# Expert phase with mixed 64-row and 128-row blocks: semaphore accounting for the hidden-layer PSUM results

A Trainium2 kernel in raw Bass, reviewed for correctness before it was run.

## The reference

~~~python
import math
import jax, jax.numpy as jnp
from jax import lax
import numpy as np
D_MODEL = 1024
BATCH = 1
SEQ = 2048
DEPTH = 1
MIX_W = 256
N_BRANCH = 4
CONV_A = 3
SC_HEADS = 4
POOL_WINDOWS = (2, 4, 8, 16)
POOL_GROUPS = len(POOL_WINDOWS)
POOL_GC = MIX_W // POOL_GROUPS
S5_GROUP_CH = 16
S5_GROUPS = MIX_W // S5_GROUP_CH
S5_STATE = 64
S5_EIG_CLIP = -1e-4
LRU_HEADS = 4
LRU_HD = MIX_W // LRU_HEADS
LRU_CONV = 4
LRU_C = 8.0
COLS_A = 3 * MIX_W
COLS_B = MIX_W
COLS_C = MIX_W
COLS_D = 2 * MIX_W
IN_COLS = COLS_A + COLS_B + COLS_C + COLS_D
N_GROUPS = 4
EXP_PER_GROUP = 8
N_EXPERTS = N_GROUPS * EXP_PER_GROUP
TOP_K = 2
D_EXPERT = 512
MOE_BLOCK = 128
EPS = 1e-6
kernel_name = "hybrid_gated_conv_pool_s5_rglru_hmoe"
def rms_norm(x, g):
    x32 = x.astype(jnp.float32)
    y = x32 * lax.rsqrt(jnp.mean(x32 * x32, axis=-1, keepdims=True) + EPS) * g.astype(jnp.float32)
    return y.astype(x.dtype)
def causal_dwconv(u, w):
    k_taps = w.shape[0]
    s = u.shape[1]
    up = jnp.pad(u, ((0, 0), (k_taps - 1, 0), (0, 0)))
    y = up[:, 0:s] * w[0]
    for k in range(1, k_taps):
        y = y + up[:, k:k + s] * w[k]
    return y
def linear_scan(a, b):
    def op(c1, c2):
        a1, b1 = c1
        a2, b2 = c2
        return a1 * a2, a2 * b1 + b2
    _, h = lax.associative_scan(op, (a, b), axis=1)
    return h
def short_conv_mixer(bg, cg, xv, conv_w):
    return bg * causal_dwconv(cg * xv, conv_w)
def pool_mixer(u, pool_w, pool_b, pool_scale):
    bn, s, _ = u.shape
    u32 = u.astype(jnp.float32)
    cs = jnp.cumsum(u32, axis=1)
    t = jnp.arange(s)
    outs = []
    for gi, w in enumerate(POOL_WINDOWS):
        c = cs[..., gi * POOL_GC:(gi + 1) * POOL_GC]
        prev = jnp.pad(c, ((0, 0), (w, 0), (0, 0)))[:, :s]
        cnt = jnp.minimum(t + 1, w).astype(jnp.float32)[None, :, None]
        outs.append((c - prev) / cnt)
    pooled = jnp.concatenate(outs, axis=-1) - u32
    pg = pooled.reshape(bn, s, POOL_GROUPS, POOL_GC)
    y = jnp.einsum('bsgc,gcd->bsgd', pg, pool_w.astype(jnp.float32)) + pool_b.astype(jnp.float32)
    return (y.reshape(bn, s, MIX_W) * pool_scale.astype(jnp.float32)).astype(u.dtype)
def s5_mixer(u, lam_re, lam_im, log_step, b_re, b_im, c_re, c_im, d, glu_w, glu_b):
    bn, s, _ = u.shape
    u32 = u.astype(jnp.float32)
    ug = u32.reshape(bn, s, S5_GROUPS, S5_GROUP_CH)
    lam = lax.complex(jnp.minimum(lam_re.astype(jnp.float32), S5_EIG_CLIP), lam_im.astype(jnp.float32))
    step = jnp.exp(log_step.astype(jnp.float32))[:, None]
    a_bar = jnp.exp(lam * step)
    coef = (a_bar - 1.0) / lam
    b_bar = coef[..., None] * lax.complex(b_re.astype(jnp.float32), b_im.astype(jnp.float32))
    bu = lax.complex(jnp.einsum('bsgh,gph->bsgp', ug, jnp.real(b_bar)),
                     jnp.einsum('bsgh,gph->bsgp', ug, jnp.imag(b_bar)))
    h = linear_scan(jnp.broadcast_to(a_bar, bu.shape), bu)
    y = (jnp.einsum('bsgp,ghp->bsgh', jnp.real(h), c_re.astype(jnp.float32))
         - jnp.einsum('bsgp,ghp->bsgh', jnp.imag(h), c_im.astype(jnp.float32)))
    y = y.reshape(bn, s, MIX_W) + d.astype(jnp.float32) * u32
    y = jax.nn.gelu(y)
    y = y * jax.nn.sigmoid(y @ glu_w.astype(jnp.float32) + glu_b.astype(jnp.float32))
    return y.astype(u.dtype)
def rglru_mixer(xb, gate_in, conv_w, conv_b, wa, ba, wx, bx, lam):
    bn, s, _ = xb.shape
    xc = (causal_dwconv(xb, conv_w) + conv_b).astype(jnp.float32)
    xh = xc.reshape(bn, s, LRU_HEADS, LRU_HD)
    r = jax.nn.sigmoid(jnp.einsum('bshc,hcd->bshd', xh, wa.astype(jnp.float32)) + ba.astype(jnp.float32)).reshape(bn, s, MIX_W)
    i = jax.nn.sigmoid(jnp.einsum('bshc,hcd->bshd', xh, wx.astype(jnp.float32)) + bx.astype(jnp.float32)).reshape(bn, s, MIX_W)
    log_a = -LRU_C * r * jax.nn.softplus(-lam.astype(jnp.float32))
    a = jnp.exp(log_a)
    mult = jnp.sqrt(-jnp.expm1(2.0 * log_a))
    h = linear_scan(a, mult * (i * xc))
    return (h * jax.nn.gelu(gate_in.astype(jnp.float32))).astype(xb.dtype)
def hybrid_mixer(xn, w_in, conv_a_w, pool_w, pool_b, pool_scale,
                 s5_lambda_re, s5_lambda_im, s5_log_step, s5_b_re, s5_b_im, s5_c_re, s5_c_im, s5_d, s5_glu_w, s5_glu_b,
                 lru_conv_w, lru_conv_b, lru_wa, lru_ba, lru_wx, lru_bx, lru_lambda,
                 merge_gate_w, merge_gate_b, branch_w, w_out):
    bn, s, d = xn.shape
    proj = xn @ w_in
    o0 = 0
    a_b = proj[..., o0:o0 + MIX_W]; a_c = proj[..., o0 + MIX_W:o0 + 2 * MIX_W]; a_x = proj[..., o0 + 2 * MIX_W:o0 + 3 * MIX_W]
    o1 = COLS_A
    p_u = proj[..., o1:o1 + COLS_B]
    o2 = o1 + COLS_B
    s_u = proj[..., o2:o2 + COLS_C]
    o3 = o2 + COLS_C
    l_x = proj[..., o3:o3 + MIX_W]; l_g = proj[..., o3 + MIX_W:o3 + 2 * MIX_W]
    ya = short_conv_mixer(a_b, a_c, a_x, conv_a_w)
    yb = pool_mixer(p_u, pool_w, pool_b, pool_scale)
    yc = s5_mixer(s_u, s5_lambda_re, s5_lambda_im, s5_log_step, s5_b_re, s5_b_im, s5_c_re, s5_c_im, s5_d, s5_glu_w, s5_glu_b)
    yd = rglru_mixer(l_x, l_g, lru_conv_w, lru_conv_b, lru_wa, lru_ba, lru_wx, lru_bx, lru_lambda)
    ys = jnp.stack([ya, yb, yc, yd], axis=2)
    branch = jnp.einsum('bskw,kwd->bskd', ys, branch_w)
    gates = jax.nn.sigmoid(xn @ merge_gate_w + merge_gate_b).reshape(bn, s, N_BRANCH, d)
    merged = jnp.sum(gates * branch, axis=2)
    return merged @ w_out
def hier_moe(xn, rg_w, rg_b, re_w, re_b, w1, w3, w2):
    bn, s, d = xn.shape
    x = xn.reshape(-1, d)
    t_tok = x.shape[0]
    x32 = x.astype(jnp.float32)
    g_prob = jax.nn.softmax(x32 @ rg_w.astype(jnp.float32) + rg_b.astype(jnp.float32), axis=-1)
    g_val, g_idx = lax.top_k(g_prob, 1)
    e_logits = (x32 @ re_w.astype(jnp.float32) + re_b.astype(jnp.float32)).reshape(t_tok, N_GROUPS, EXP_PER_GROUP)
    sel = jnp.take_along_axis(e_logits, g_idx[:, :, None], axis=1)[:, 0]
    e_val, e_idx = lax.top_k(sel, TOP_K)
    weights = jax.nn.softmax(e_val, axis=-1) * g_val
    expert_ids = g_idx * EXP_PER_GROUP + e_idx
    tk = t_tok * TOP_K
    flat_e = expert_ids.reshape(-1).astype(jnp.int32)
    flat_w = weights.reshape(-1)
    flat_tok = jnp.repeat(jnp.arange(t_tok, dtype=jnp.int32), TOP_K)
    order = jnp.argsort(flat_e)
    se = flat_e[order]
    counts = jnp.bincount(flat_e, length=N_EXPERTS)
    padded = ((counts + MOE_BLOCK - 1) // MOE_BLOCK) * MOE_BLOCK
    pad_end = jnp.cumsum(padded)
    pad_start = pad_end - padded
    start = jnp.cumsum(counts) - counts
    rank = jnp.arange(tk, dtype=jnp.int32) - start[se]
    dest = pad_start[se] + rank
    n_rows = (-(-tk // MOE_BLOCK)) * MOE_BLOCK + N_EXPERTS * MOE_BLOCK
    n_blocks = n_rows // MOE_BLOCK
    buf_tok = jnp.zeros((n_rows,), jnp.int32).at[dest].set(flat_tok[order])
    buf_w = jnp.zeros((n_rows,), jnp.float32).at[dest].set(flat_w[order])
    block_e = jnp.minimum(jnp.searchsorted(pad_end, jnp.arange(n_blocks) * MOE_BLOCK, side='right'), N_EXPERTS - 1)
    xs = x[buf_tok].reshape(n_blocks, MOE_BLOCK, d)
    def expert_block(args):
        xb, e = args
        h = jax.nn.silu(xb @ w1[e]) * (xb @ w3[e])
        return h @ w2[e]
    ys = lax.map(expert_block, (xs, block_e)).reshape(n_rows, d).astype(jnp.float32) * buf_w[:, None]
    out = jnp.zeros((t_tok, d), jnp.float32).at[buf_tok].add(ys)
    return out.reshape(bn, s, d).astype(xn.dtype)
def setup_inputs(seed: int = 0) -> dict:
    key = jax.random.key(seed)
    ks = iter(jax.random.split(key, 64))
    L, D, W = DEPTH, D_MODEL, MIX_W
    def nrm(shape, scale):
        return jax.random.normal(next(ks), shape, jnp.float32) * scale
    def unif(shape, lo, hi):
        return jax.random.uniform(next(ks), shape, jnp.float32, lo, hi)
    x = nrm((BATCH, SEQ, D), 1.0)
    norm1_g = 1.0 + nrm((L, D), 0.02)
    w_in = nrm((L, D, IN_COLS), D ** -0.5)
    conv_a_w = nrm((L, CONV_A, W), CONV_A ** -0.5)
    pool_w = nrm((L, POOL_GROUPS, POOL_GC, POOL_GC), POOL_GC ** -0.5)
    pool_b = nrm((L, POOL_GROUPS, POOL_GC), 0.01)
    pool_scale = 1.0 + nrm((L, W), 0.02)
    s5_lambda_re = -0.5 + nrm((L, S5_GROUPS, S5_STATE), 0.01)
    s5_lambda_im = math.pi * jnp.broadcast_to(jnp.arange(S5_STATE, dtype=jnp.float32), (L, S5_GROUPS, S5_STATE)) + nrm((L, S5_GROUPS, S5_STATE), 0.01)
    s5_log_step = unif((L, S5_GROUPS), math.log(1e-3), math.log(1e-1))
    s5_b_re = nrm((L, S5_GROUPS, S5_STATE, S5_GROUP_CH), (2.0 * S5_GROUP_CH) ** -0.5)
    s5_b_im = nrm((L, S5_GROUPS, S5_STATE, S5_GROUP_CH), (2.0 * S5_GROUP_CH) ** -0.5)
    s5_c_re = nrm((L, S5_GROUPS, S5_GROUP_CH, S5_STATE), 0.5)
    s5_c_im = nrm((L, S5_GROUPS, S5_GROUP_CH, S5_STATE), 0.5)
    s5_d = nrm((L, W), 0.5)
    s5_glu_w = nrm((L, W, W), W ** -0.5)
    s5_glu_b = nrm((L, W), 0.01)
    lru_conv_w = nrm((L, LRU_CONV, W), LRU_CONV ** -0.5)
    lru_conv_b = nrm((L, W), 0.01)
    lru_wa = nrm((L, LRU_HEADS, LRU_HD, LRU_HD), LRU_HD ** -0.5)
    lru_ba = nrm((L, LRU_HEADS, LRU_HD), 0.01)
    lru_wx = nrm((L, LRU_HEADS, LRU_HD, LRU_HD), LRU_HD ** -0.5)
    lru_bx = nrm((L, LRU_HEADS, LRU_HD), 0.01)
    a0 = unif((L, W), 0.9, 0.999) ** (1.0 / LRU_C)
    lru_lambda = jnp.log(a0) - jnp.log1p(-a0)
    merge_gate_w = nrm((L, D, N_BRANCH * D), D ** -0.5)
    merge_gate_b = nrm((L, N_BRANCH * D), 0.01)
    branch_w = nrm((L, N_BRANCH, W, D), W ** -0.5)
    w_out = nrm((L, D, D), D ** -0.5)
    norm2_g = 1.0 + nrm((L, D), 0.02)
    router_group_w = nrm((L, D, N_GROUPS), D ** -0.5)
    router_group_b = nrm((L, N_GROUPS), 0.01)
    router_expert_w = nrm((L, D, N_EXPERTS), D ** -0.5)
    router_expert_b = nrm((L, N_EXPERTS), 0.01)
    expert_w1 = nrm((L, N_EXPERTS, D, D_EXPERT), D ** -0.5)
    expert_w3 = nrm((L, N_EXPERTS, D, D_EXPERT), D ** -0.5)
    expert_w2 = nrm((L, N_EXPERTS, D_EXPERT, D), D_EXPERT ** -0.5)
    final_norm_g = 1.0 + nrm((D,), 0.02)
    return {
        "x": x, "norm1_g": norm1_g, "w_in": w_in, "conv_a_w": conv_a_w,
        "pool_w": pool_w, "pool_b": pool_b, "pool_scale": pool_scale,
        "s5_lambda_re": s5_lambda_re, "s5_lambda_im": s5_lambda_im, "s5_log_step": s5_log_step,
        "s5_b_re": s5_b_re, "s5_b_im": s5_b_im, "s5_c_re": s5_c_re, "s5_c_im": s5_c_im,
        "s5_d": s5_d, "s5_glu_w": s5_glu_w, "s5_glu_b": s5_glu_b,
        "lru_conv_w": lru_conv_w, "lru_conv_b": lru_conv_b, "lru_wa": lru_wa, "lru_ba": lru_ba,
        "lru_wx": lru_wx, "lru_bx": lru_bx, "lru_lambda": lru_lambda,
        "merge_gate_w": merge_gate_w, "merge_gate_b": merge_gate_b, "branch_w": branch_w, "w_out": w_out,
        "norm2_g": norm2_g, "router_group_w": router_group_w, "router_group_b": router_group_b,
        "router_expert_w": router_expert_w, "router_expert_b": router_expert_b,
        "expert_w1": expert_w1, "expert_w3": expert_w3, "expert_w2": expert_w2,
        "final_norm_g": final_norm_g,
    }
def reference(x, norm1_g, w_in, conv_a_w, pool_w, pool_b, pool_scale,
              s5_lambda_re, s5_lambda_im, s5_log_step, s5_b_re, s5_b_im, s5_c_re, s5_c_im,
              s5_d, s5_glu_w, s5_glu_b, lru_conv_w, lru_conv_b, lru_wa, lru_ba, lru_wx, lru_bx, lru_lambda,
              merge_gate_w, merge_gate_b, branch_w, w_out, norm2_g,
              router_group_w, router_group_b, router_expert_w, router_expert_b,
              expert_w1, expert_w3, expert_w2, final_norm_g):
    h = x
    for l in range(DEPTH):
        xn = rms_norm(h, norm1_g[l])
        h = h + hybrid_mixer(xn, w_in[l], conv_a_w[l], pool_w[l], pool_b[l], pool_scale[l],
                             s5_lambda_re[l], s5_lambda_im[l], s5_log_step[l], s5_b_re[l], s5_b_im[l],
                             s5_c_re[l], s5_c_im[l], s5_d[l], s5_glu_w[l], s5_glu_b[l],
                             lru_conv_w[l], lru_conv_b[l], lru_wa[l], lru_ba[l], lru_wx[l], lru_bx[l], lru_lambda[l],
                             merge_gate_w[l], merge_gate_b[l], branch_w[l], w_out[l])
        xn = rms_norm(h, norm2_g[l])
        h = h + hier_moe(xn, router_group_w[l], router_group_b[l], router_expert_w[l], router_expert_b[l],
                         expert_w1[l], expert_w3[l], expert_w2[l])
    return rms_norm(h, final_norm_g)
_drawn_inputs = setup_inputs
def setup_inputs(seed=0):
    import zlib
    import numpy as np
    out = dict(_drawn_inputs(seed))
    spreads = {}
    factors = {'pool_b': 4.077,
     'pool_scale': 3.086,
     's5_lambda_re': 64.0,
     's5_glu_b': 64.0,
     'lru_ba': 57.208,
     'lru_bx': 61.257,
     'merge_gate_b': 6.692,
     'router_group_b': 13.586,
     'router_expert_b': 14.796,
     'final_norm_g': 7.197,
     's5_lambda_im': 3.225,
     's5_log_step': 3.409,
     's5_b_re': 4.188,
     's5_b_im': 3.875,
     's5_c_re': 4.076,
     's5_c_im': 3.955,
     's5_glu_w': 4.44,
     'lru_conv_b': 3.62,
     'norm2_g': 3.028}
    for name, (base, spread) in spreads.items():
        noise = np.random.default_rng([zlib.crc32(name.encode()), seed]).standard_normal(out[name].shape)
        drawn = base * np.exp(spread * noise) if base else spread * noise
        out[name] = __import__('jax').numpy.asarray(drawn.astype(out[name].dtype))
    for name, factor in factors.items():
        out[name] = (out[name] * factor).astype(out[name].dtype)
    return out
~~~

## The kernel before

This version deadlocked:

~~~text
DeadlockException: Deadlock detected!
simulate(): machine quiescent with 10 timeline(s) still parked — deadlock:
  core 0 I-4534: parked on SemWait { wait: SyncWait { sync_type: semaphore, id: 107, ant_name: Some("w2_high"), wait_mode: sem_ge_reg, wait_value: None, wait_reg: Some("Pool_tmp_4531") }, receive_overhead_ns: 35 }
  core 0 I-4536: parked on DeviceAcquire { device: Engine { engine: Pool, component: WAIT_STAGE }, role: OTHER, parts: DeviceParts { mask: 65535, mode: 0 } }
  core 0 I-4890: parked on SemWait { wait: SyncWait { sync_type: semaphore, id: 133, ant_name: Some("h_split"), wait_mode: sem_ge_reg, wait_value: None, wait_reg: Some("PE_tmp_4781") }, receive_overhead_ns: 12 }
  core 0 I-5082: parked on SemWait { wait: SyncWait { sync_type: semaphore, id: 131, ant_name: Some("h_turned"), wait_mode: sem_ge_reg, wait_value: None, wait_reg: Some("Activation_tmp_5079") }, receive_overhead_ns: 8 }
  core 0 I-5084: parked on DeviceAcquire { device: Engine { engine: Activation, component: WAIT_STAGE }, role: OTHER, parts: DeviceParts { mask: 65535, mode: 0 } }
  core 0 I-5086: parked on DeviceAcquire { device: Engine { engine: Activation, component: WAIT_STAGE }, role: OTHER, parts: DeviceParts { mask: 65535, mode: 0 } }
  core 0 I-5400: parked on SemWait { wait: SyncWait { sync_type: semaphore, id: 127, ant_name: Some("h_psum"), wait_mode: sem_ge_reg, wait_value: None, wait_reg: Some("DVE_tmp_5397") }, receive_overhead_ns: 7 }
[cut]
~~~

Parts that the change does not touch are left out, as marked.

~~~python
import math
from contextlib import ExitStack
import concourse.bass as bass
from concourse import mybir
F32 = mybir.dt.float32
F32R = mybir.dt.float32r
I32 = mybir.dt.int32
U32 = mybir.dt.uint32
ALU = mybir.AluOpType
ACT = mybir.ActivationFunctionType
AX = mybir.AxisListType
ds = bass.ds
P = 128
T = 2048
D = 1024
KD = D // P
TT = T // P
W = 256
NF = 14
NBR = 4
G, EPG = 4, 8
E = G * EPG
DE = 512
FE = DE // P
R = G + E
HB = P // 2
NSTEP = (T - P) // HB
NB = 94
EPS = 1e-6
GELU_C = 0.044715
GELU_S = math.sqrt(2.0 / math.pi)
MAGIC = 12582912.0
# ... lines 33 to 74 left out
def mix_branches(nc, io, dram, held_sems):
    CT = 512
    CH = T // CT
    TC = CT // P
    NS = 8
    MAXW = 16
    FIRST_F = [8, 9]
    SLOT_F = [10, 11, 12, 13, 6, 7, 2, 0, 4, 3, 1, 5]
    DVE_STEPS = 108
    with ExitStack() as ctx:
        def sb(name, shape, dt=F32):
            return ctx.enter_context(nc.sbuf_tensor(name, shape, dt))
        def sem(name):
            held_sems.append(nc.alloc_semaphore(name))
            return held_sems[-1]
        ps = [ctx.enter_context(nc.psum_tensor(f"mixps{i}", [P, CT], F32)) for i in range(8)]
# ... lines 91 to 99 left out
        PRE = KD + len(FIRST_F)
# ... lines 101 to 103 left out
        NW = 7
# ... lines 105 to 111 left out
        BT = [sb(f"BT{i}", [P, 2, P]) for i in range(2)]
# ... lines 113 to 118 left out
        LCB, PB, PSC, SD, GB, BA, BX, LAM = range(8)
# ... lines 120 to 153 left out
        F_ORDER = FIRST_F + SLOT_F
# ... lines 155 to 170 left out
        GPER, BPER = gr.per, br.per
        def held(eng, value):
            return value if isinstance(value, int) else eng.snap(value)
        GLU_EARLY = KD
# ... lines 175 to 194 left out
        DVE_TABS = 4
        TAB_STEPS = 6 * (CT.bit_length() - 1)
# ... lines 197 to 306 left out
        def _(act):
# ... lines 308 to 326 left out
            DST = {0: bgcg[:, 0], 1: bgcg[:, 1], 2: bgcg[:, 2], 3: bgcg[:, 3],
# ... lines 328 to 479 left out
        def _(dve):
# ... lines 481 to 598 left out
            def trip(c, last):
# ... lines 600 to 653 left out
                def pool_mix():
                    dve.wait_ge(ys_out[1], 16 * c + 16)
                    H = MAXW - 1
                    N = CT + H
# ... lines 658 to 744 left out
def merge_branches(nc, io, dram, logits, done_sems):
    TM = 512
    TRIPS = T // TM
    MT = TM // P
    RSQ = 14
    NORM_STEPS = 1 + RSQ
    STEP_DVE = NBR - 1
    TRIP_DVE = KD * STEP_DVE + MT * NORM_STEPS
    WK = KD + 2
    PIECE = 4
    PIECES = (KD + 2 * NBR) // PIECE
    SU = NBR
    assert PIECES == MT == 4
    with ExitStack() as ctx:
        def sb(name, shape, dt=F32):
            return ctx.enter_context(nc.sbuf_tensor(name, shape, dt))
        def sem(name):
            return ctx.enter_context(nc.semaphore(name))
        ps = [ctx.enter_context(nc.psum_tensor(f"mrgps{i}", [P, 512], F32)) for i in range(5)]
# ... lines 764 to 779 left out
        FILL = (NB + E) * HB // (TRIPS * KD)
        zeros = sb("zeros", [FILL // 2, 256])
        zeros_set, zeros_out = sem("zeros_set"), sem("zeros_out")
        GPER = BPER = KD * SU + 2 * MT
# ... lines 784 to 1054 left out
def route(nc, logits, table, pos, wts, ends, wt):
    with ExitStack() as ctx:
        def sb(name, shape, dt=F32):
            return ctx.enter_context(nc.sbuf_tensor(name, shape, dt))
        def sem(name):
            return ctx.enter_context(nc.semaphore(name))
        rank_ps, tot_ps, tab_ps = (ctx.enter_context(nc.psum_tensor(f"rtps{i}", [P, 512], F32)) for i in range(3))
        NBT = table.shape[1]
        RANKS = 4096
# ... lines 1064 to 1080 left out
        V, U = sb("V", [P, TT, 2, P], F32R), sb("U", [P, TT, 2, NBT], F32R)
# ... lines 1082 to 1156 left out
            TTc(dd[:], m2[:], m1[:], ALU.subtract).then_inc(d2_ready, 1)
            first_hot(oh[1][:], em[:], m2[:], io_e[:], E, eq[:], ei[:, :, 1])
            TTc(hot[:], oh[0][:], oh[1][:], ALU.add).then_inc(hot_ready, 1)
            dve.wait_ge(e2_done, 1)
            s.link(dve.tensor_scalar(gsum[:], dd[:], 1.0, None, ALU.add))
            s.link(dve.reciprocal(gsum[:], gsum[:]))
            s.link(TTc(gsum[:], gsum[:], gval[:], ALU.mult))
            s.mark(dve.tensor_copy(wts[:, :, 0], gsum[:]))
            s.mark(TTc(wts[:, :, 1], gsum[:], dd[:], ALU.mult))
            dve.wait_ge(ranks, 1)
            s.link(dve.tensor_copy(tot[:].rearrange("p t e -> p (t e)"), tot_ps[:]))
            s.link(dve.memset(cum[:, 0], 0.0))
            for i in range(1, TT):
                s.link(TTc(cum[:, i], cum[:, i - 1], tot[:, i - 1], ALU.add))
            s.link(TTc(cnt[:], cum[:, TT - 1], tot[:, TT - 1], ALU.add))
            s.link(TTc(big[:], cnt[:].unsqueeze(2).to_broadcast([P, E, NSTEP]), io_over[:].unsqueeze(1).to_broadcast([P, E, NSTEP]), ALU.is_gt))
            s.link(dve.tensor_reduce(nb[:], big[:], AX.X, ALU.add))
            s.link(dve.tensor_scalar(nb[:], nb[:], 1.0, None, ALU.add))
            s.link(dve.memset(e1[:], 1.0))
            s.link(dve.tensor_tensor_scan(nbi[:], e1[:], nb[:], 0.0, ALU.mult, ALU.add))
            s.mark(dve.memset(ends[:, 0:1], 0))
            s.mark(dve.tensor_copy(ends[:, 1:E + 1], nbi[:]))
            s.link(dve.tensor_scalar(nbe[:], nbi[:], -1.0, float(RANKS), ALU.add, ALU.mult))
            s.link(TTc(off[:].rearrange("p t e -> p (t e)"), rank_ps[:], cum[:].rearrange("p t e -> p (t e)"), ALU.add))
            s.link(TTc(off[:], off[:], row(nbe[:], E), ALU.add))
            for k in range(2):
                s.link(TTc(eq[:], oh[k][:], off[:], ALU.mult))
                s.link(dve.tensor_reduce(posf[:, :, k], eq[:], AX.X, ALU.add))
            s.link(dve.tensor_copy(pos[:], posf[:]))
            s.mark(dve.tensor_scalar(posb[:], pos[:], RANKS.bit_length() - 1, None, ALU.logical_shift_right))
            s.mark(dve.tensor_scalar(posq[:], pos[:], HB.bit_length() - 1, RANKS // HB - 1, ALU.logical_shift_right, ALU.bitwise_and))
            s.link(dve.tensor_scalar(poss[:], pos[:], RANKS - 1, None, ALU.bitwise_and))
            s.mark(dve.tensor_copy(blkf[:], posb[:]))
            s.mark(dve.tensor_copy(backf[:], posq[:]))
            s.link(dve.tensor_copy(slotf[:], poss[:]))
            s.link(dve.tensor_scalar(backf[:], backf[:], -1.0, 0.0, ALU.add, ALU.max))
            s.link(dve.scalar_tensor_tensor(backm[:], backf[:], 1.0, backf[:], ALU.min, ALU.add))
            s.link(TTc(blkf[:], blkf[:], backf[:], ALU.subtract))
            s.link(dve.scalar_tensor_tensor(slotf[:], backm[:], -float(HB), slotf[:], ALU.mult, ALU.add))
            s.link(TTc(ei[:], ei[:], blkf[:], ALU.add))
            s.link(dve.scalar_tensor_tensor(posf[:], ei[:], float(HB), slotf[:], ALU.mult, ALU.add))
            s.mark(dve.tensor_copy(pos[:], posf[:]))
            for k in range(2):
                s.mark(TTc(V[:, :, k], row(io_s[:], P), bc(slotf[:, :, k], P), ALU.is_equal))
                s.link(TTc(U[:, :, k], row(io_b[:], NBT), bc(blkf[:, :, k], NBT), ALU.is_equal))
                s.link(TTc(U[:, :, k], U[:, :, k].bitcast(F32), bc(io_tok[:], NBT), ALU.mult))
                dve.sem_inc(uv_ready, 1)
            dve.wait_ge(tab_ready, 1)
            s.link(dve.tensor_copy(table[:], tab_ps[:, 0:NBT]))
class ExpertWeights:
    def __init__(self, ctx, nc, io):
        def sb(name, shape, dt):
            return ctx.enter_context(nc.sbuf_tensor(name, shape, dt))
        def sem(name):
            return ctx.enter_context(nc.semaphore(name))
        self.io = io
        self.raw13, self.hi13, self.lo13 = (sb(f"w13_{n}", [P, 4, KD * P * 2], dt) for n, dt in (("raw", F32), ("hi", F32R), ("lo", F32R)))
        self.raw2, self.hi2, self.lo2 = (sb(f"w2_{n}", [P, FE, D], dt) for n, dt in (("raw", F32), ("hi", F32R), ("lo", F32R)))
        self.in13, self.in2 = [sem(f"w13_in{i}") for i in range(4)], sem("w2_in")
        self.last13, self.last2 = self.lo13, self.lo2
        self.high13, self.split13, self.high2, self.split2 = sem("w13_high"), sem("w13_split"), sem("w2_high"), sem("w2_split")
    def load13(self, eng, e, i):
        name, q = ("expert_w1", "expert_w3")[i // 2], KD * P // 2 * (i % 2)
        src = self.io[name][0, ds(e, 1), q:q + KD * P // 2, :].rearrange("o (k p) n -> p (o k) n", p=P)
        eng.dma_start(self.raw13[:, i].rearrange("p (k n) -> p k n", n=DE), src).then_inc(self.in13[i], 16)
    def load2(self, eng, e):
        eng.dma_start(self.raw2[:], self.io["expert_w2"][0, ds(e, 1)].rearrange("o (k p) n -> p (o k) n", p=P)).then_inc(self.in2, 16)
    def write_high13(self, act, e, i):
        act.wait_ge(self.in13[i], e * 16 + 16)
        act.activation(self.hi13[:, i], self.raw13[:, i], ACT.Copy).then_inc(self.high13, 1)
    def write_high2(self, act, e):
        act.wait_ge(self.in2, e * 16 + 16)
        for f in range(FE):
            act.activation(self.hi2[:, f], self.raw2[:, f], ACT.Copy).then_inc(self.high2, 1)
    def write_low13(self, eng, e, i):
        eng.wait_ge(self.high13, e * 4 + (i + 1))
        eng.tensor_tensor(self.lo13[:, i], self.raw13[:, i], self.hi13[:, i].bitcast(F32), ALU.subtract).then_inc(self.split13, 1)
    def write_low2(self, eng, e):
        for f in range(FE):
            eng.wait_ge(self.high2, e * 4 + (f + 1))
            eng.tensor_tensor(self.lo2[:, f], self.raw2[:, f], self.hi2[:, f].bitcast(F32), ALU.subtract).then_inc(self.split2, 1)
def run_experts(nc, dram, table, ends, wt):
    HC = 256
    with ExitStack() as ctx:
        def sb(name, shape, dt=F32):
            return ctx.enter_context(nc.sbuf_tensor(name, shape, dt))
        def sem(name):
            return ctx.enter_context(nc.semaphore(name))
        ps = [ctx.enter_context(nc.psum_tensor(f"exps{i}", [P, 512], F32)) for i in range(8)]
        tbank, gate_ps, up_ps, tail_ps, ybank = ps[0:2], ps[2], ps[3:5], ps[5], ps[6:8]
        hbank, half_ps = (tail_ps, gate_ps), (up_ps[0], up_ps[1])
        xg = sb("xg", [P, D])
        x_hi, x_lo = sb("xT_hi", [P, KD, P], F32R), sb("xT_lo", [P, KD, P], F32R)
        xT = sb("xT_half", [P, KD, HB])
        idx = sb("idx", [P, 1], I32)
        th, gg, hg = sb("th", [P, DE]), sb("gg", [P, DE]), sb("hg", [P, 2, HC])
        h_hi, h_lo = sb("hT_hi", [P, FE, P], F32R), sb("hT_lo", [P, FE, P], F32R)
        hT = sb("hT_half", [P, FE, HB])
        up_row = sb("up_rows", [HB, 2, HC])
        ysb = sb("ysb", [P, 2, 512])
        ident = sb("x_ident", [P, P])
        idz, idn = sem("x_ident_zero"), sem("x_ident_set")
        idx_set, gathered, turned, x_high, x_split = sem("idx_set"), sem("gathered"), sem("x_turned"), sem("x_high"), sem("x_split")
        h_ps, tanh_d, gate_d, gated = sem("h_psum"), sem("h_tanh"), sem("h_gate"), sem("h_gated")
        h_turned, h_high, h_split = sem("h_turned"), sem("h_high"), sem("h_split")
        y_ps, y_free, y_out = sem("y_psum"), sem("y_read"), [sem(f"y_out{i}") for i in range(2)]
        up_set, x_plain, raw_read, half_tanh_d, half_gate_d = sem("up_rows_set"), sem("x_plain"), sem("raw_read"), sem("half_tanh"), sem("half_gate")
        passed = sem("x_passed")
        block = ctx.enter_context(nc.Block())
        def over_blocks(eng, half_block, block_of):
            def expert(e, split):
                b0 = eng.value_load(ends[0:1, ds(e, 1)], min_val=0, max_val=NB - 1)
                b1 = eng.value_load(ends[0:1, ds(e + 1, 1)], min_val=1, max_val=NB - 1)
                last = eng.snap(b1 - 1)
                with eng.If(b0 < last):
                    with eng.Fori(b0, last) as g:
                        half_block(g, e)
                block_of(last, e, split)
            with eng.Fori(0, E - 1) as e:
                expert(e, True)
            expert(E - 1, False)
        @block.sync
        def _(sp):
            sp.sem_inc(raw_read, 3)
            with sp.Fori(0, E - 1) as e:
                blocks = sp.value_load(ends[0:1, ds(e + 1, 1)], min_val=1, max_val=NB - 1)
                for i in range(4):
                    sp.wait_ge(wt.split13, e * 4 + (i + 1))
                    if i == 0:
                        sp.sem_inc(passed, 1)
                        sp.wait_ge(raw_read, blocks * 2)
                        sp.sem_inc(passed, 1)
                    wt.load13(sp, e + 1, i)
                sp.wait_ge(wt.split2, e * 4 + 4)
                sp.sem_inc(passed, 1)
                sp.wait_ge(raw_read, blocks * 2 + 1)
                sp.sem_inc(passed, 1)
                wt.load2(sp, e + 1)
        @block.gpsimd
        def _(pool):
            def gather(g):
                pool.wait_ge(turned, g * 2 + 2)
                pool.sem_inc(passed, 1)
                pool.tensor_copy(idx[:], table[:, ds(g, 1)]).then_inc(idx_set, 1)
                pool.wait_ge(idx_set, g + 1)
                pool.sem_inc(passed, 1)
                pool.indirect_dma_start(xg[:], None, dram["xn"], bass.IndirectOffsetOnAxis(idx[:], 0)).then_inc(gathered, 16)
            def half_block(g, e):
                gather(g + 2)
            def one(g, e, split):
                gather(g + 2)
                if split:
                    wt.write_low2(pool, pool.snap(e + 1))
            gather(0)
            pool.memset(ident[:], 0.0).then_inc(idz, 1)
            pool.wait_ge(idz, 1)
            pool.affine_select(out=ident[:], in_=ident[:], compare_op=ALU.not_equal, fill=1.0, base=0,
                               pattern=[[-1, P]], channel_multiplier=1).then_inc(idn, 1)
            gather(1)
            over_blocks(pool, half_block, one)
            total = pool.value_load(ends[0:1, E:E + 1], min_val=1, max_val=NB - 1)
            pool.wait_ge(gathered, total * 16 + 32)
            pool.sem_inc(passed, 1)
        @block.tensor
        def _(pe):
            def turn_x(g, h):
                if h == 0:
                    pe.wait_ge(gathered, g * 16 + 16)
                for k in range(4):
                    last = pe.transpose(tbank[h][:, k * P:(k + 1) * P], xg[:, (4 * h + k) * P:(4 * h + k + 1) * P], ident[:])
                last.then_inc(turned, 1)
            def turn_h(g, j):
                pe.wait_ge(gated, g * 2 + (j + 4))
                for c in range(2):
                    last = pe.transpose(hbank[j][:, c * P:(c + 1) * P], hg[:, j, c * P:(c + 1) * P], ident[:])
                last.then_inc(h_turned, 1)
            def expand(g, e4):
                pe.wait_ge(x_split, g * 2 + 2)
                for bank, w, first, n in ((gate_ps, 0, 0, DE), (up_ps[0], 1, 0, HC), (up_ps[1], 1, HC, HC)):
                    for k in range(KD):
                        if k % 4 == 0:
                            pe.wait_ge(wt.split13, e4 + (2 * w + k // 4 + 1))
                        cols = slice(k % 4 * DE + first, k % 4 * DE + first + n)
                        for i, (x, weights) in enumerate(((x_hi, wt.hi13), (x_hi, wt.lo13), (x_lo, wt.hi13))):
                            last = pe.matmul(bank[:, 0:n], x[:, k], weights[:, 2 * w + k // 4, cols],
                                             start=(k + i == 0), stop=(k == KD - 1 and i == 2))
                    last.then_inc(h_ps, 1)
            def contract(g, f):
                if f % 2 == 0:
                    pe.wait_ge(h_split, g * 2 + (f // 2 + 2))
                for c in range(2):
                    if f == 0:
                        pe.wait_ge(y_free, g * 2 + (c + 2))
                    for i, (x, weights) in enumerate(((h_hi, wt.hi2), (h_hi, wt.lo2), (h_lo, wt.hi2))):
                        last = pe.matmul(ybank[c][:], x[:, f], weights[:, f, c * 512:(c + 1) * 512],
                                         start=(f + i == 0), stop=(f == FE - 1 and i == 2))
                    if f == FE - 1:
                        last.then_inc(y_ps, 1)
            def half_expand(g, e1):
                pe.wait_ge(x_plain, g * 2 + 2)
                for j in range(2):
                    for k in range(KD):
                        cols = slice(k % 4 * DE + j * HC, k % 4 * DE + (j + 1) * HC)
                        for w in range(2):
                            if j == 0 and k % 4 == 0:
                                pe.wait_ge(wt.in13[2 * w + k // 4], e1 * 16)
                            last = pe.matmul(half_ps[j][w * HB:(w + 1) * HB, 0:HC], xT[:, k], wt.raw13[:, 2 * w + k // 4, cols],
                                             start=(k == 0), stop=(k == KD - 1))
                    last.then_inc(h_ps, 1)
            def half_contract(g, f, e1):
                if f == 0:
                    pe.wait_ge(y_free, g * 2 + 3)
                    pe.wait_ge(wt.in2, e1 * 16)
                if f % 2 == 0:
                    pe.wait_ge(h_split, g * 2 + (f // 2 + 2))
                for c in range(2):
                    last = pe.matmul(ybank[0][c * HB:(c + 1) * HB, :], hT[:, f], wt.raw2[:, f, c * 512:(c + 1) * 512],
                                     start=(f == 0), stop=(f == FE - 1))
                    if f == FE - 1:
                        last.then_inc(y_ps, 1)
            def half_block(g, e1):
                half_expand(g, e1)
                turn_h(g, 0)
                turn_x(g + 1, 0)
                turn_x(g + 1, 1)
                for f in range(FE):
                    if f == 1:
                        turn_h(g, 1)
                    half_contract(g, f, e1)
            def one(g, e4):
                expand(g, e4)
                turn_h(g, 0)
                turn_x(g + 1, 0)
                turn_x(g + 1, 1)
                pe.wait_ge(wt.split2, e4 + 4)
                for f in range(FE):
                    if f == 1:
                        turn_h(g, 1)
                    contract(g, f)
            pe.sem_inc(turned, 2)
            pe.sem_inc(h_ps, 2)
            pe.sem_inc(h_turned, 1)
            pe.sem_inc(y_ps, 1)
            pe.wait_ge(idn, 1)
            turn_x(0, 0)
            turn_x(0, 1)
            with pe.Fori(0, E) as e:
                b0 = pe.value_load(ends[0:1, ds(e, 1)], min_val=0, max_val=NB - 1)
                b1 = pe.value_load(ends[0:1, ds(e + 1, 1)], min_val=1, max_val=NB - 1)
                e4, e1 = pe.snap(e * 4), pe.snap(e + 1)
                final = pe.snap(b1 - 1)
                with pe.If(b0 < final):
                    with pe.Fori(b0, final) as g:
                        half_block(g, e1)
                one(final, e4)
        @block.scalar
        def _(act):
            act.sem_inc(y_free, 3)
            act.sem_inc(h_high, 1)
            for n in range(2):
                act.sem_inc(y_out[n], 16)
            def high_x(g, h):
                act.wait_ge(turned, g * 2 + (h + 3))
                act.activation(x_hi[:, 4 * h:4 * h + 4].rearrange("p k t -> p (k t)"), tbank[h][:], ACT.Copy).then_inc(x_high, 1)
            def tanh(g):
                act.wait_ge(h_ps, g * 3 + 3)
                act.activation(th[:], gate_ps[:], ACT.Tanh, scale=0.5).then_inc(tanh_d, 1)
            def high_h(g, j):
                act.wait_ge(h_turned, g * 2 + (j + 2))
                act.activation(h_hi[:, 2 * j:2 * j + 2].rearrange("p f t -> p (f t)"), hbank[j][:, 0:HC], ACT.Copy).then_inc(h_high, 1)
            def half_tanh(g, j):
                act.wait_ge(h_ps, g * 3 + (j + 3))
                act.activation(th[0:HB, j * HC:(j + 1) * HC], half_ps[j][0:HB, 0:HC], ACT.Tanh, scale=0.5).then_inc(half_tanh_d, 1)
                act.activation(up_row[:, j], half_ps[j][HB:P, 0:HC], ACT.Copy).then_inc(up_set, 1)
            def half_h(g, j):
                act.wait_ge(h_turned, g * 2 + (j + 2))
                act.activation(hT[:, 2 * j:2 * j + 2], hbank[j][:, 0:HC].rearrange("p (f t) -> p f t", t=P)[:, :, 0:HB],
                               ACT.Copy).then_inc(h_split, 1)
            def half_block(g, e):
                half_tanh(g, 0)
                half_tanh(g, 1)
                act.sem_inc(raw_read, 1)
                half_h(g, 0)
                high_x(g + 1, 0)
                high_x(g + 1, 1)
                half_h(g, 1)
                act.sem_inc(h_high, 2)
                act.sem_inc(tanh_d, 1)
                act.wait_ge(y_ps, g * 2 + 3)
                act.sem_inc(raw_read, 1)
                for n in range(2):
                    act.wait_ge(y_out[n], g * 16 + 16)
                act.activation(ysb[:, 0], ybank[0][:], ACT.Copy, scale=0.5).then_inc(y_free, 1)
                act.sem_inc(y_free, 1)
                act.wait_ge(y_free, g * 2 + 5)
                for n in range(2):
                    act.dma_start(dram["y"][ds(act.snap(g + e) * HB, HB), n * 512:(n + 1) * 512], ysb[n * HB:(n + 1) * HB, 0]).then_inc(y_out[n], 16)
            def one(g, e, split):
                nxt = act.snap(e + 1) if split else None
                tanh(g)
                if nxt is not None:
                    for i in range(2):
                        wt.write_high13(act, nxt, i)
                act.sem_inc(raw_read, 2)
                act.sem_inc(half_tanh_d, 2)
                act.sem_inc(up_set, 2)
                high_h(g, 0)
                high_x(g + 1, 0)
                high_x(g + 1, 1)
                high_h(g, 1)
                if nxt is not None:
                    for i in range(2, 4):
                        wt.write_high13(act, nxt, i)
                for n in range(2):
                    act.wait_ge(y_ps, g * 2 + (n + 2))
                    act.wait_ge(y_out[n], g * 16 + 16)
                    act.activation(ysb[:, n], ybank[n][:], ACT.Copy, scale=0.5).then_inc(y_free, 1)
                    act.wait_ge(y_free, g * 2 + (n + 4))
                    act.dma_start(dram["y"][ds(act.snap(g + e) * HB, P), n * 512:(n + 1) * 512], ysb[:, n]).then_inc(y_out[n], 16)
                if nxt is not None:
                    wt.write_high2(act, nxt)
            high_x(0, 0)
            high_x(0, 1)
            over_blocks(act, half_block, one)
            total = act.value_load(ends[0:1, E:E + 1], min_val=1, max_val=NB - 1)
            for n in range(2):
                act.wait_ge(y_out[n], total * 16 + 16)
            act.sem_inc(passed, 1)
        @block.vector
        def _(dve):
            dve.memset(hg[:], 0.0).then_inc(gated, 1)
            dve.wait_ge(gated, 1)
            dve.sem_inc(gated, 2)
            dve.sem_inc(h_split, 1)
            def gate(g):
                dve.wait_ge(tanh_d, g + 1)
                dve.scalar_tensor_tensor(gg[:], th[:], 1.0, gate_ps[:], ALU.add, ALU.mult).then_inc(gate_d, 1)
            def gate_up(g, j):
                dve.wait_ge(gate_d, g + 1)
                dve.wait_ge(h_ps, g * 3 + (j + 4))
                dve.tensor_tensor(hg[:, j], gg[:, j * HC:(j + 1) * HC], up_ps[j][:, 0:HC], ALU.mult).then_inc(gated, 1)
            def low_h(g, j):
                dve.wait_ge(h_high, g * 2 + (j + 2))
                hi, lo = (t[:, 2 * j:2 * j + 2].rearrange("p f t -> p (f t)") for t in (h_hi, h_lo))
                dve.tensor_tensor(lo, hbank[j][:, 0:HC], hi.bitcast(F32), ALU.subtract).then_inc(h_split, 1)
            def low_x(g, h):
                dve.wait_ge(x_high, g * 2 + (h + 1))
                turned_x = tbank[h][:].rearrange("p (k t) -> p k t", t=P)
                dve.tensor_copy(xT[:, 4 * h:4 * h + 4], turned_x[:, :, 0:HB]).then_inc(x_plain, 1)
                hi, lo = (t[:, 4 * h:4 * h + 4].rearrange("p k t -> p (k t)") for t in (x_hi, x_lo))
                dve.tensor_tensor(lo, tbank[h][:], hi.bitcast(F32), ALU.subtract).then_inc(x_split, 1)
            def half_gate(g, j):
                cols = slice(j * HC, (j + 1) * HC)
                gated_ps = half_ps[j][0:HB, HC:2 * HC]
                dve.wait_ge(half_tanh_d, g * 2 + (j + 1))
                dve.wait_ge(up_set, g * 2 + (j + 1))
                dve.scalar_tensor_tensor(gated_ps, th[0:HB, cols], 1.0, half_ps[j][0:HB, 0:HC], ALU.add, ALU.mult).then_inc(half_gate_d, 1)
                dve.wait_ge(half_gate_d, g * 2 + (j + 1))
                dve.tensor_tensor(hg[0:HB, j], gated_ps, up_row[:, j], ALU.mult).then_inc(gated, 1)
            def half_block(g, e):
                half_gate(g, 0)
                half_gate(g, 1)
                dve.sem_inc(gate_d, 1)
                low_x(g + 1, 0)
                low_x(g + 1, 1)
            def one(g, e, split):
                nxt = dve.snap(e + 1) if split else None
                gate(g)
                if nxt is not None:
                    wt.write_low13(dve, nxt, 0)
                gate_up(g, 0)
                gate_up(g, 1)
                dve.sem_inc(half_gate_d, 2)
                low_h(g, 0)
                low_x(g + 1, 0)
                low_x(g + 1, 1)
                low_h(g, 1)
                if nxt is not None:
                    for i in range(1, 4):
                        wt.write_low13(dve, nxt, i)
            low_x(0, 0)
            low_x(0, 1)
            over_blocks(dve, half_block, one)
def combine(nc, io, dram, pos, wts, out):
    with ExitStack() as ctx:
        def sb(name, shape, dt=F32):
            return ctx.enter_context(nc.sbuf_tensor(name, shape, dt))
        def sem(name):
            return ctx.enter_context(nc.semaphore(name))
        B, Q = 8, 2
        y = [sb(f"cy{k}", [P, B, D]) for k in range(2)]
        h = sb("ch", [P, B, D])
        o = sb("co", [P, B, D])
        sqj = sb("csq", [P, 2, D])
        fg = sb("fg", [P, D])
        ssq, msq, rst, rh, rt = (sb(f"c_st{i}", [P, B]) for i in range(5))
        idx = sb("cidx", [P, 2, TT], I32)
        y_in = [sem(f"cy_in{b}") for b in range(B)]
        h_in, o_out = ([sem(f"{n}{b}") for b in range(B // Q)] for n in ("ch_in", "co_out"))
        fg_in, acc, sq, done, step = sem("fg_in"), sem("c_sums"), sem("c_squares"), sem("c_done"), sem("c_steps")
        idx_set = sem("c_idx")
        block = ctx.enter_context(nc.Block())
        @block.sync
        def _(sp):
            def load_h(i):
                sp.dma_start(h[:, i % B], dram["h"][i * P:(i + 1) * P, :]).then_inc(h_in[i % B // Q], 16)
            for i in range(B):
                load_h(i)
                if i == 1:
                    sp.dma_start(fg[:], io["final_norm_g"].rearrange("(a n) -> a n", a=1).partition_broadcast(P)).then_inc(fg_in, 16)
            for i in range(TT):
                sp.wait_ge(done, i + 1)
                if i + B < TT:
                    load_h(i + B)
                sp.dma_start(out[0, i * P:(i + 1) * P, :], o[:, i % B]).then_inc(o_out[i % B // Q], 16)
            for b in range(B // Q):
                sp.wait_ge(o_out[b], 16 * Q * TT // B)
        @block.gpsimd
        def _(pool):
            for k in range(2):
                pool.tensor_copy(idx[:, k], pos[:, :, k]).then_inc(idx_set, 1)
            pool.wait_ge(idx_set, 2)
            for i in range(TT):
                b = i % B
                if i >= B:
                    pool.wait_ge(acc, 2 * (i - B) + 2)
                for k in range(2):
                    pool.indirect_dma_start(y[k][:, b], None, dram["y"], bass.IndirectOffsetOnAxis(idx[:, k, i:i + 1], 0)).then_inc(y_in[b], 16)
        @block.scalar
        def _(act):
            for i in range(TT):
                b = i % B
                act.wait_ge(acc, 2 * i + 2)
                if i >= 2:
                    act.wait_ge(sq, i - 1)
                act.activation(sqj[:, i % 2], h[:, b], ACT.Square, accum_out=ssq[:, b:b + 1]).then_inc(sq, 1)
        @block.vector
        def _(dve):
            s = Steps(dve, step)
            def add(i):
                b, turn = i % B, i // B + 1
                dve.wait_ge(h_in[b // Q], 16 * Q * turn)
                dve.wait_ge(y_in[b], 32 * turn)
                for k in range(2):
                    dve.scalar_tensor_tensor(h[:, b], y[k][:, b], wts[:, i, k:k + 1], h[:, b], ALU.mult, ALU.add).then_inc(acc, 1)
                    dve.wait_ge(acc, 2 * i + k + 1)
            def norms(q):
                first = q * Q
                four = slice(first % B, first % B + Q)
                dve.wait_ge(sq, first + Q)
                s.link(dve.tensor_scalar(msq[:, four], ssq[:, four], 1.0 / D, EPS, ALU.mult, ALU.add))
                rsqrt_steps(dve, s, msq[:, four], rh[:, four], rst[:, four], rt[:, four])
                dve.wait_ge(fg_in, 16)
                for i in range(first, first + Q):
                    b = i % B
                    if i >= B:
                        dve.wait_ge(o_out[b // Q], 16 * Q * (i // B))
                    dve.scalar_tensor_tensor(o[:, b], h[:, b], rst[:, b:b + 1], fg[:], ALU.mult, ALU.mult).then_inc(done, 1)
            for q in range(TT // Q):
                for i in range(q * Q, (q + 1) * Q):
                    add(i)
                    if i % Q == 0 and q:
                        norms(q - 1)
            norms(TT // Q - 1)
def trunk(nc, io, out):
    dram = {
        "xT": nc.dram_tensor("xn1_feature_major", [KD, P, T], F32, kind="Internal").ap(),
        "ys": nc.dram_tensor("branches", [NBR, 2, P, T], F32, kind="Internal").ap(),
        "h": nc.dram_tensor("residual", [T, D], F32, kind="Internal").ap(),
        "xn": nc.dram_tensor("xn2", [T, D], F32, kind="Internal").ap(),
        "y": nc.dram_tensor("expert_rows", [(NB + E) * HB, D], F32, kind="Internal").ap(),
    }
    with ExitStack() as ctx:
        wts = ctx.enter_context(nc.sbuf_tensor("wts", [P, TT, 2], F32))
        pos = ctx.enter_context(nc.sbuf_tensor("pos", [P, TT, 2], I32))
        table = ctx.enter_context(nc.sbuf_tensor("table", [P, NB + 2], I32))
        ends = ctx.enter_context(nc.sbuf_tensor("ends", [P, E + 1], I32))
        mix_sems = []
        mix_branches(nc, io, dram, mix_sems)
        with nc.sbuf_tensor("logits", [P, TT, R], F32) as logits:
# ... lines 1637 to 1642 left out
_INS = ["x", "norm1_g", "w_in", "conv_a_w", "pool_w", "pool_b", "pool_scale", "s5_lambda_re", "s5_lambda_im", "s5_log_step",
# ... lines 1644 to 1646 left out
def kernel(**inputs):
# ... lines 1648 to 1653 left out
    for name in _INS:
        a = _np.ascontiguousarray(inputs[name])
        arrays[f"in_{name}_dram"] = a
        io[name] = nc.dram_tensor(f"in_{name}_dram", a.shape, _mybir.dt.from_np(a.dtype), kind="ExternalInput").ap()
    out = nc.dram_tensor("out_dram", (1, T, D), F32, kind="ExternalOutput").ap()
# ... lines 1659 to 1662 left out
~~~

## The change

Each expert runs zero or more 64-row blocks on the raw fp32 weights, then one 128-row block on split weights. The waits on the per-block semaphores are derived from the global block number `g`, so both block kinds must advance each of those semaphores by the same amount. The change has the tensor engine add one extra `h_ps` count at the start of `half_expand`, making three per block as in `expand`. The waits in `half_tanh` move up by one to match.

~~~diff
--- before.py
+++ after.py
@@ -1353,8 +1353,9 @@
                     if f == FE - 1:
                         last.then_inc(y_ps, 1)
             def half_expand(g, e1):
                 pe.wait_ge(x_plain, g * 2 + 2)
+                pe.sem_inc(h_ps, 1)
                 for j in range(2):
                     for k in range(KD):
                         cols = slice(k % 4 * DE + j * HC, k % 4 * DE + (j + 1) * HC)
                         for w in range(2):
@@ -1424,9 +1425,9 @@
             def high_h(g, j):
                 act.wait_ge(h_turned, g * 2 + (j + 2))
                 act.activation(h_hi[:, 2 * j:2 * j + 2].rearrange("p f t -> p (f t)"), hbank[j][:, 0:HC], ACT.Copy).then_inc(h_high, 1)
             def half_tanh(g, j):
-                act.wait_ge(h_ps, g * 3 + (j + 3))
+                act.wait_ge(h_ps, g * 3 + (j + 4))
                 act.activation(th[0:HB, j * HC:(j + 1) * HC], half_ps[j][0:HB, 0:HC], ACT.Tanh, scale=0.5).then_inc(half_tanh_d, 1)
                 act.activation(up_row[:, j], half_ps[j][HB:P, 0:HC], ACT.Copy).then_inc(up_set, 1)
             def half_h(g, j):
                 act.wait_ge(h_turned, g * 2 + (j + 2))
~~~

## The check

The check is the build for the chip, then a run in the instruction-level simulator with its race detector on. The run must end, and the outputs must be finite and agree with the reference within bounds. The ways it can end:

A. it passes
B. a data race: two accesses to the same memory (SBUF, PSUM or DRAM) that nothing orders, a PSUM bank conflict among them
C. a semaphore race: a wait that different increments can meet, or an increment or clear that is not ordered with a wait and can change what the wait sees
D. deadlock or hang: instructions wait on each other for ever, whether the build finds the cycle, the simulator stops, or the run times out
E. NaN or inf turns up in an output or on the way
F. wrong values: finite, but they differ from the reference by more than the check allows
G. a read of memory that was never written or still holds another tile's data, or an access out of bounds
H. the build refuses the kernel: no space, an operand or instruction that the hardware rules do not allow, or a check of the builder such as low-precision accumulation
I. the chip stops the program with an error

## The review, before the run

**`h_ps`, the changed count.** It starts at 2.
- A full block adds three. `tanh` waits for 3g+3, and `gate_up` waits for 3g+4 and 3g+5.
- A half block now adds one by `pe.sem_inc(h_ps, 1)` (to 3g+3), then one per `j` (3g+4, 3g+5). `half_tanh` waits for `g * 3 + (j + 4)`, which matches.
- The old code added two per half block, so a following `gate_up(g, 1)` starved. That agrees with the DVE parked on `h_psum`.
- The plain increment cannot overtake older ones. It follows `pe.wait_ge(x_plain, g * 2 + 2)`. That count comes from `low_x(g, 1)`, which follows the previous block's last `h_ps` wait, directly on DVE or through `half_tanh_d`.

**Other counts per block, both kinds.**
- `turned`, `h_turned`, `gated`, `h_split`, `h_high`, `y_ps`, `y_free`, `half_tanh_d`, `up_set`, `half_gate_d` and `raw_read` each advance by 2.
- `tanh_d` and `gate_d` advance by 1, and each `y_out[n]` by 16. The initial values fit the waits.
- `raw_read`: the last half block, `blocks - 2`, brings it to 3+2(blocks-2)+1 = 2·blocks for `raw13`, then 2·blocks+1 for `raw2`. Both match SP's waits.

**`y_free`.** In a half block, `act.sem_inc(y_free, 1)` may land before the activation's own increment. A following full `contract` with c=0 waits for only 2g+2, which either increment could meet. However, PE has by then passed `turn_h(g, 0)`. That depends on `tanh(g)`, which ACT issues only after `act.wait_ge(y_free, g * 2 + 5)` of the half block. It is ordered indirectly.

**PSUM.**
- `half_ps` is reused only after `gated`.
- `hbank` is reused only after `h_split`.
- `tbank[1]` is still read by the subtract in `low_x` when `x_plain` fires, but `turn_x(g + 1, 1)` follows a `gated` wait on later DVE work.
- The two accumulation groups in one bank use partitions 0–63 and 64–127, so their zero regions are disjoint quadrants, as the Trainium skill's PSUM page requires.

**SBUF.** `hg` is zeroed at the start, so transposing 128 rows is defined. `th`, `up_row`, `hT`, `xT`, `x_hi` and `h_hi` are each reused behind a PE or DVE dependency.

**Output staging, `ysb`: the least trusted place.**
- A half block puts both column halves into `ysb[:, 0]`, with the second half in partitions 64–127. It issues two DMAs from `ysb[n*HB:(n+1)*HB, 0]`, each counting on its own `y_out[n]`. The n=1 DMA therefore reads `ysb[64:128, 0]` and signals only `y_out[1]`.
- The next full block, at n=0, does `act.wait_ge(y_out[n], g * 16 + 16)` on `y_out[0]` alone, then writes all of `ysb[:, 0]`.
- Take half block 0, then full block 1. The n=0 activation requires `y_out[0]` ≥ 32. The wait for `y_out[1]` ≥ 32 comes only at n=1, after that write.
- No other engine waits on `y_out`, and `y_ps` and `y_free` say nothing about DMA completion. The Trainium skill's DMA page states that completion is not FIFO per issuing engine, so `y_out[0]` does not vouch for the later DMA.
- The read of `ysb[64:128, 0]` and the ACT write are therefore unordered. On the clock there is a whole full block between them, so values would probably be right, but a happens-before detector should object.
- A half block is safe here because it waits on both `y_out` semaphores. Full after full is safe because each slot has its own semaphore.
- The old run stopped before this point. PE was parked on `h_split` in the full block after its first half block, so that block's output stage never ran.

**Numerics and layout.** Rank 128 maps one block back at slot 0, and rank 192 two back at slot 0. Row (blk+e)·64+slot matches the DMA destination. Packed positions reach about 94·4096, below 2^24.

Chances: A 10%, B 73%, C 7%, D 4%, E 1%, F 3%, G 1%, H 1%, I 0%.

Forecast: B

## The result

The version failed with a data race.

~~~text
RaceCondition: Single-core race (core 0)
WRITE(ysb) without proper synchronization with prior op READ(ysb) that updates y_out1 to 64, but this WRITE only waited on y_out1 >= 48 since its last clear or decrement (24 increments before that are not counted). The prior op is SDMA packets on HWDGE queue of Activation (qActDynamicHW) engines 0,1,2,3,4,5,6,7,8,9,10,11,12,13,14,15 (#5 on engine 0).
Prior Instruction I-5042 : ACT DMACopy out=[dt.float32@expert_rows_set:R[Activation_tmp_5040][[1024, 64], [1, 512]], R64[Activation_bcreg1_lo:Activation_bcreg1_hi]] in=[dt.float32@ysb_set+65536:[[1024, 64], [1, 512]], R64[Activation_bcreg1_lo:Activation_bcreg1_hi]] queue=qActDynamicHW mode=Copy oob_is_err=True cce_op=AluOpType.bypass single_packet=False ant_dge_precooked=False  update:S[y_out1]+=16
Current Instruction I-5094 : ACT Activation wait:S[y_out0]>=R[Activation_tmp_5091] out=[dt.float32@ysb_set:[[1024, 128], [1, 512]]] in=[dt.float32@exps6_set:[[512, 128], [1, 512]], 0, 0.5, 0] func=ActivationFunctionType.Copy  update:S[y_read]++1
~~~

## The repair

A later version passed the same check. Against the failing version:

~~~diff
--- before.py
+++ after.py
@@ -1247,18 +1247,19 @@
         hbank, half_ps = (tail_ps, gate_ps), (up_ps[0], up_ps[1])
         xg = sb("xg", [P, D])
         x_hi, x_lo = sb("xT_hi", [P, KD, P], F32R), sb("xT_lo", [P, KD, P], F32R)
         xT = sb("xT_half", [P, KD, HB])
         idx = sb("idx", [P, 1], I32)
         th, gg, hg = sb("th", [P, DE]), sb("gg", [P, DE]), sb("hg", [P, 2, HC])
         h_hi, h_lo = sb("hT_hi", [P, FE, P], F32R), sb("hT_lo", [P, FE, P], F32R)
         hT = sb("hT_half", [P, FE, HB])
         up_row = sb("up_rows", [HB, 2, HC])
+        yhalf = sb("y_half", [P, 512])
         ysb = sb("ysb", [P, 2, 512])
         ident = sb("x_ident", [P, P])
         idz, idn = sem("x_ident_zero"), sem("x_ident_set")
         idx_set, gathered, turned, x_high, x_split = sem("idx_set"), sem("gathered"), sem("x_turned"), sem("x_high"), sem("x_split")
         h_ps, tanh_d, gate_d, gated = sem("h_psum"), sem("h_tanh"), sem("h_gate"), sem("h_gated")
         h_turned, h_high, h_split = sem("h_turned"), sem("h_high"), sem("h_split")
         y_ps, y_free, y_out = sem("y_psum"), sem("y_read"), [sem(f"y_out{i}") for i in range(2)]
         up_set, x_plain, raw_read, half_tanh_d, half_gate_d = sem("up_rows_set"), sem("x_plain"), sem("raw_read"), sem("half_tanh"), sem("half_gate")
         passed = sem("x_passed")
@@ -1439,25 +1440,26 @@
                 act.sem_inc(raw_read, 1)
                 half_h(g, 0)
                 high_x(g + 1, 0)
                 high_x(g + 1, 1)
                 half_h(g, 1)
                 act.sem_inc(h_high, 2)
                 act.sem_inc(tanh_d, 1)
                 act.wait_ge(y_ps, g * 2 + 3)
                 act.sem_inc(raw_read, 1)
-                for n in range(2):
-                    act.wait_ge(y_out[n], g * 16 + 16)
-                act.activation(ysb[:, 0], ybank[0][:], ACT.Copy, scale=0.5).then_inc(y_free, 1)
+                act.wait_ge(y_out[0], g * 16 + 16)
+                act.sem_inc(passed, 1)
+                act.wait_ge(y_out[1], g * 16 + 16)
+                act.activation(yhalf[:], ybank[0][:], ACT.Copy, scale=0.5).then_inc(y_free, 1)
                 act.sem_inc(y_free, 1)
                 act.wait_ge(y_free, g * 2 + 5)
                 for n in range(2):
-                    act.dma_start(dram["y"][ds(act.snap(g + e) * HB, HB), n * 512:(n + 1) * 512], ysb[n * HB:(n + 1) * HB, 0]).then_inc(y_out[n], 16)
+                    act.dma_start(dram["y"][ds(act.snap(g + e) * HB, HB), n * 512:(n + 1) * 512], yhalf[n * HB:(n + 1) * HB]).then_inc(y_out[n], 16)
             def one(g, e, split):
                 nxt = act.snap(e + 1) if split else None
                 tanh(g)
                 if nxt is not None:
                     for i in range(2):
                         wt.write_high13(act, nxt, i)
                 act.sem_inc(raw_read, 2)
                 act.sem_inc(half_tanh_d, 2)
                 act.sem_inc(up_set, 2)
~~~

## Which parts matter

Each of these was run through the same check:

- only the part of the repair at lines 1256 to 1256 (from `ysb = sb("ysb", [P, 2, 512])`) of the failing version: failed with a data race, as before
- the repair without its part at lines 1448 to 1450 (from `for n in range(2):`) of the failing version: read memory that it had not written, or went out of bounds ("RuntimeError: Attempt to read data for sbuf tensor y_half (id: 147) accessed memory that's potentially conflicting with /   - V (line 1058, ")
- the repair without its part at lines 1454 to 1454 (from `act.dma_start(dram["y"][ds(act.snap(g + e) * HB, HB), n * 512:(n + 1) `) of the failing version: failed with a data race, as before

## Why

**The fault.** The slot `ysb[:, 0]` is read by DMAs that count on two semaphores, but one of its writers waits on only one of them. None of these lines was touched by the change.

- A half block fills all 128 partitions of `ysb[:, 0]`. It then issues two DMAs from `ysb[n*HB:(n+1)*HB, 0]`, each with `.then_inc(y_out[n], 16)`. The n=1 DMA reads partitions 64 to 127 and reports only to `y_out[1]`.
- A full block, at n=0, does `act.wait_ge(y_out[n], g * 16 + 16)` on `y_out[0]` alone. It then writes `act.activation(ysb[:, n], ybank[n][:], ...)`, which is the whole of `ysb[:, 0]`. Its wait on `y_out[1]` comes only at n=1, after that write.

**The arithmetic.** Each `y_out[n]` starts at 16 and gains 16 per block, so block g takes it to 16·(g+2).

- The prior read takes `y_out1` to 64, so it belongs to block g=2. Its source `ysb_set+65536` with rows of 1024 elements starts at partition 64. It is therefore the n=1 DMA of a half block.
- That half block waited for `y_out[1]` ≥ 2·16+16 = 48, which is the 48 in the message.
- The current write carries a wait on `y_out0` and reads `exps6`, which is `ybank[0]`. In a half block the last wait before the activation is on `y_out[1]`, so this write is n=0 of a full block.
- Any block between the two would have waited for `y_out[1]` ≥ 64, so the write is in block g=3. It waits for `y_out[0]` ≥ 64 and for nothing that covers the n=1 DMA of block 2.

**The `h_ps` lines.** They play no part in the race. They end the deadlock, so the run reaches the output stage of a full block that follows a half block.

**The repair.** It gives half blocks their own buffer, `yhalf`. The half block's activation writes it, and both half-block DMAs read it. `ysb[:, 0]` is then read only by full-block DMAs that count on `y_out[0]`, which is exactly what the n=0 write waits for. `yhalf` is rewritten only after waits on both semaphores. This removes the conflicting access, so it is a cure and does not merely silence the check.

**What the runs of parts decide.**
- The allocation of `yhalf` alone still races, as expected, since nothing uses it.
- Without the new DMA source, the DMAs still read `ysb` and the race stays.
- Without the part at 1448 to 1450, the activation still fills `ysb` while the DMAs read `yhalf`, and the run fails on an unwritten read.

All three parts are needed together: the last two by these runs, the allocation by the code, since both of the others name `yhalf`.

**Not settled.**
- The part at 1448 to 1450 holds both the new activation target and the `act.sem_inc(passed, 1)` placed between the two waits. No run separates them, so whether that increment is needed is unknown. The argument above does not rest on it.
- Keeping `ysb` and having the full block wait on both `y_out` before its n=0 write should also order the pair (not run).
- The message does not say which expert block 2 belongs to.
- The remark about 24 uncounted increments is not explained by anything shown.

## On a chip

Harm is possible: the n=1 DMA is issued after the n=0 DMA, and the Trainium skill's DMA page gives the full count on a DMA's own completion semaphore as the sign that its data has landed, so `y_out[0]` reaching its count does not show that the other DMA has finished reading `ysb[64:128, 0]`, and a late read would send the next block's values to DRAM. By the code, the tanh, the gating, the transposes and nearly the whole contraction of the next block lie between the DMA's issue and the overwrite, so it would probably be rare. No chip run is shown.

## The review in hindsight

The review was right in letter and in place. The deciding step was to ask, for each half of `ysb[:, 0]`, which semaphore its DMA reports to, and then which semaphore the next writer waits on: "The wait for `y_out[1]` ≥ 32 comes only at n=1, after that write." It worked this with half block 0 and full block 1; the tool reported the same pair at blocks 2 and 3.

There are two small flaws. The review leans on completion not being FIFO, but the n=1 DMA is the later of the two, so even FIFO completion would not let `y_out[0]` vouch for it. The review also says "On the clock there is a whole full block between them". `expand` of the next block waits on `x_split` and `wt.split13`, not on ACT's output stage, so it can run before the half block's DMAs are even issued. Only the work from `tanh(g)` on is sure to follow them, because ACT issues it after the DMAs. The window is shorter than stated, though this does not alter the forecast.

The sentence that PE was parked "in the full block after its first half block" is an inference, and the code bears it out. The deadlock text does not name the trip, but DVE waits on `h_psum` only in `gate_up`, which only full blocks run, and a second half block before it would have parked ACT on `h_psum` instead of `h_turned`.

## What to carry to other kernels

When two kinds of loop trip share a staging buffer, list for every byte range which completion semaphore each reading DMA raises, and check that every later writer of those bytes, in either kind of trip, waits on all of them, unless something else orders the pair. A scheme of one semaphore per slot is sound only while each slot's readers count on that slot's own semaphore; once one slot is split over two semaphores, a writer that waits on only one of them is not ordered with the other reader, unless something else orders the pair. After a deadlock is cured, review what comes after the old stopping point as if it were new, since the stopped run never got that far.
